# A change to a kernel

A Trainium2 kernel in raw Bass. Each change is traced through the code before it is run; then its result is given, and at the end why.

## The inputs

From the reference program:

~~~python
D_MODEL = 2048
BATCH = 1
SEQ = 256
DEPTH = 1
DEC_BATCH = 8
DEC_SEQ = 4
PAST_LEN = 256
PAGE_SIZE = 128
HEAD_DIM = 128
N_HEADS_TOTAL = D_MODEL // HEAD_DIM
N_HEADS_B = N_HEADS_TOTAL // 2
N_GROUPS_A = N_HEADS_TOTAL - N_HEADS_B
W_B = N_HEADS_B * HEAD_DIM
W_A = N_GROUPS_A * HEAD_DIM
D_MIX = W_A + W_B
CHUNK = 128
MOBA_BLOCK = 256
MOBA_TOPK = 3
MOBA_GATHER_ROWS = 64
NUM_BUCKETS = 32
MAX_DISTANCE = 1024
CONV_W = 3
D_FF = ((8 * D_MODEL // 3 + 127) // 128) * 128
ALPHA = (2 * DEPTH) ** 0.25
BETA = (8 * DEPTH) ** -0.25
LN_EPS = 1e-5
NEG_INF = -1e30
kernel_name = 'hymba_gmlp_moba_convffn_decoder_step'
_drawn_inputs = setup_inputs
def setup_inputs(seed: int = 0) -> dict:
    key = jax.random.key(seed)
    ks = jax.random.split(key, 32)
    f32 = jnp.float32
    n_pages = PAST_LEN // PAGE_SIZE
    n_used = DEC_BATCH * n_pages
    n_phys = n_used + max(1, n_used // 4)
    def nrm(k, shape, s):
        return jax.random.normal(k, shape, f32) * s
    page_table = jax.random.permutation(ks[0], n_phys)[:n_used].reshape(DEC_BATCH, n_pages).astype(jnp.int32)
    return {
        'x_prompt': nrm(ks[1], (BATCH, SEQ, D_MODEL), 1.0),
        'x_sample': nrm(ks[2], (DEC_BATCH, DEC_SEQ, D_MODEL), 1.0),
        'cache_k': nrm(ks[3], (DEPTH, n_phys, PAGE_SIZE, N_HEADS_B, HEAD_DIM), 1.0),
        'cache_v': nrm(ks[4], (DEPTH, n_phys, PAGE_SIZE, N_HEADS_B, HEAD_DIM), 1.0),
        'state_ffn_conv': nrm(ks[5], (DEPTH, DEC_BATCH, CONV_W - 1, 2 * D_FF), 1.0),
        'page_table': page_table,
        'c_prompt': nrm(ks[6], (BATCH, D_MODEL), 1.0),
        'c_sample': nrm(ks[7], (DEC_BATCH, D_MODEL), 1.0),
        'w_ada': nrm(ks[8], (DEPTH, D_MODEL, 6 * D_MODEL), 0.5 * D_MODEL ** -0.5),
        'b_ada': nrm(ks[9], (DEPTH, 6 * D_MODEL), 0.02),
        'w_in': nrm(ks[10], (DEPTH, D_MODEL, 3 * W_B + 2 * W_A), D_MODEL ** -0.5),
        'ln_sgu_g': 1.0 + nrm(ks[11], (DEPTH, W_A), 0.1),
        'ln_sgu_b': nrm(ks[12], (DEPTH, W_A), 0.02),
        'w_s': nrm(ks[13], (DEPTH, N_GROUPS_A, CHUNK, CHUNK), CHUNK ** -0.5),
        'b_s': 1.0 + nrm(ks[14], (DEPTH, N_GROUPS_A, CHUNK), 0.1),
        'rel_bias': nrm(ks[15], (NUM_BUCKETS, N_HEADS_B), 0.5),
        'norm_a_g': 1.0 + nrm(ks[16], (DEPTH, W_A), 0.1),
        'norm_b_g': 1.0 + nrm(ks[17], (DEPTH, W_B), 0.1),
        'w_out': nrm(ks[18], (DEPTH, D_MIX, D_MODEL), BETA * D_MIX ** -0.5),
        'ln1_g': 1.0 + nrm(ks[19], (DEPTH, D_MODEL), 0.1),
        'ln1_b': nrm(ks[20], (DEPTH, D_MODEL), 0.02),
        'w_up': nrm(ks[21], (DEPTH, D_MODEL, 2 * D_FF), D_MODEL ** -0.5),
        'w_conv': nrm(ks[22], (DEPTH, CONV_W, 2 * D_FF), CONV_W ** -0.5),
        'b_conv': nrm(ks[23], (DEPTH, 2 * D_FF), 0.02),
        'w_down': nrm(ks[24], (DEPTH, D_FF, D_MODEL), BETA * D_FF ** -0.5),
        'ln2_g': 1.0 + nrm(ks[25], (DEPTH, D_MODEL), 0.1),
        'ln2_b': nrm(ks[26], (DEPTH, D_MODEL), 0.02),
    }
def setup_inputs(seed=0):
    import zlib
    import numpy as np
    out = dict(_drawn_inputs(seed))
    spreads = {}
    factors = {'ln_sgu_b': 2.905,
     'b_s': 6.115,
     'norm_a_g': 5.522,
     'norm_b_g': 5.584,
     'ln1_b': 2.878,
     'b_conv': 8.0,
     'ln2_b': 2.907}
    for name, (base, spread) in spreads.items():
        noise = np.random.default_rng([zlib.crc32(name.encode()), seed]).standard_normal(out[name].shape)
        drawn = base * np.exp(spread * noise) if base else spread * noise
        out[name] = __import__('jax').numpy.asarray(drawn.astype(out[name].dtype))
    for name, factor in factors.items():
        out[name] = (out[name] * factor).astype(out[name].dtype)
    return out
~~~

## The kernel

This version passes the check below. Parts that the changes do not touch are left out, as marked.

~~~python
import math
from contextlib import ExitStack
import concourse.bass as bass
import numpy as np
from concourse import mybir
F32 = mybir.dt.float32
F32R = mybir.dt.float32r
I32 = mybir.dt.int32
ALU = mybir.AluOpType
ACT = mybir.ActivationFunctionType
AX = mybir.AxisListType
P = 128
D = 2048
# ... lines 14 to 21 left out
KT = D // P
# ... lines 23 to 34 left out
RING = 4
# ... lines 36 to 44 left out
TD_IN, TD_OUT = 0, 3 * 40
TD_UP = [3 * 48, 3 * 60, 3 * 72]
# ... lines 47 to 54 stand in the diff
C_ID, C_TRI, C_M32, C_MP, C_MN, C_BD = 0, 128, 256, 512, 544, 576
C_ALL = 608
# ... lines 57 to 80 left out
class Steps:
    def __init__(self, eng, sem):
        self.eng, self.sem, self.n, self.it, self.per, self.start = eng, sem, 0, None, 0, 0
    def link(self, ins):
        self.n += 1
        ins.then_inc(self.sem, 1)
        self.eng.wait_ge(self.sem, self.n if self.it is None else self.it * self.per + self.n)
    def enter(self, it, per):
        self.it, self.per, self.start = it, per, self.n
    def leave(self, iterations):
        assert self.n - self.start == self.per, (self.n - self.start, self.per)
        self.n += self.per * (iterations - 1)
        self.it = None
def decoder_layer_program(nc, io, n_phys):
    with ExitStack() as ctx:
        base = (nc.sbuf_base + 31) // 32 * 32
        ctx.enter_context(nc.sbuf_tensor("arena", [P, SBUF_BYTES // 4], F32))
        top = 0
        def place(name, shape, dt=F32, over=None):
            nonlocal top
            size = (4 * int(np.prod(shape[1:])) + 31) // 32 * 32
            offset = top if over is None else over
            if over is None:
# ... lines 104 to 106 left out
        T = KT * ROWS
        xT, _ = place("xT", [P, T])
        hH, o_h = place("hH", [P, T], F32R)
        hL, _ = place("hL", [P, T], F32R)
        modT, _ = place("modT", [P, 96 * MODS])
        vec, _ = place("vec", [P, V_ALL])
        cst, _ = place("cst", [P, C_ALL])
        ones, _ = place("ones", [P, P])
        cT, _ = place("cT", [P, KT * 32])
        raw, _ = place("raw", [P, RING * SLAB])
        wH, _ = place("wH", [P, RING * SLAB], F32R)
        wL, _ = place("wL", [P, RING * SLAB], F32R)
        ada, _ = place("ada", [P, RING * 1024])
        adaS, _ = place("adaS", [P, 512])
        past, _ = place("past", [P, 2 * FT * 16])
        wsT, o_ws = place("wsT", [P, HEADS * P])
        bd, o_bd = place("bd", [SAMP, HEADS * SAMP])
        small, _ = place("small", [P, 160])
        cw, _ = place("cw", [P, 16])
        pages, _ = place("pages", [1, 16], I32)
        S4, o_s4 = place("S4", [P, 4 * ROWS])
        RN, _ = place("RN", [P, 2 * ROWS], over=o_s4)
# ... lines 129 to 134 left out
        mix, _ = place("mix", [P, 32 * ROWS], F32R, over=o_proj)
        H32, _ = place("H32", [P, 4 * ROWS], over=o_v)
        hot, _ = place("hot", [BUCKETS + 1, REL_N], over=o_vn)
        rbias, _ = place("rbias", [BUCKETS + 1, HEADS], over=o_vn + 1568)
        bvec, _ = place("bvec", [HEADS, 2 * REL_N], over=o_vn + 1632)
        RR, _ = place("RR", [P, 2 * ROWS], over=o_vas)
        VA, _ = place("VA", [P, 2 * 1024], over=o_va)
        Tm, _ = place("Tm", [P, 2 * 512], over=o_s4)
        Lp, _ = place("Lp", [P, 2 * 384], over=o_va)
        Pp, _ = place("Pp", [P, 2 * 384], over=o_va + 3072)
        PTp, _ = place("PTp", [P, 2 * 384], over=o_va + 6144)
        TB, _ = place("TB", [P, HEADS * 256], over=o_h)
        BS, _ = place("BS", [P, 1024], over=o_h + 8192)
        Ls, _ = place("Ls", [P, 2 * ROWS], over=o_h + 8192)
        SBi, _ = place("SBi", [P, 2 * ROWS], over=o_h + 12288)
        E4, _ = place("E4", [P, 2 * TOK], over=o_h + 14592)
        Qm, _ = place("Qm", [P, 2 * 256], over=o_h + 14624)
        PTs, _ = place("PTs", [P, 4 * P], over=o_h + 16672)
        PN, _ = place("PN", [SAMP, 2 * P], over=o_h + 18720)
        KV, _ = place("KV", [P, 2 * 2048], over=o_h + 20480)
        SG, _ = place("SG", [P, 1024], over=o_h + 28672)
        SH, _ = place("SH", [P, 1024], over=o_h + 32768)
        PTm, _ = place("PTm", [P, 2 * 512], over=o_ws)
        OS, _ = place("OS", [P, 2 * P], over=o_bd)
        top = region
        ffH, _ = place("ffH", [P, 16 * ROWS], F32R)
        ffL, _ = place("ffL", [P, 16 * ROWS], F32R)
        U, _ = place("U", [P, 4 * UW])
        CV, o_cv = place("CV", [P, 4 * CW])
        SA, o_sa = place("SA", [P, 2 * CW])
        Ff, _ = place("Ff", [P, 2 * ROWS])
        E, _ = place("E", [P, 2 * FT * 18])
        DG, _ = place("DG", [P, 6 * P], over=o_cv)
        H2, _ = place("H2", [P, 4 * ROWS], over=o_sa)
        ps = ctx.enter_context(nc.psum_tensor("ps", [P, 8, 512], F32))
        bias_rows = nc.dram_tensor("bias_rows", [2 * HEADS, REL_N], F32, kind="Internal").ap()
        ident = cst[:, C_ID:C_ID + P]
        def sem(name):
            return ctx.enter_context(nc.semaphore(name))
# ... lines 174 to 179 left out
        ada_used = sem("ada_used")
        bank_full = [sem(f"bank_full{i}") for i in range(8)]
# ... lines 182 to 186 left out
        adaS_ready = sem("adaS_ready")
# ... lines 188 to 208 left out
        JOBS = {}
        def take(pe, job, bank, it=0, per=0):
            if taken[bank]:
                pe.wait_ge(bank_free[bank], taken[bank] + it * per)
            JOBS[job] = (bank, done[bank], taken[bank], per)
            taken[bank] += 1
            return ps[:, bank, :]
        def fill(ins, job):
            done[JOBS[job][0]] += 1
            ins.then_inc(bank_full[JOBS[job][0]], 1)
        def filled(eng, job, it=0):
            bank, n, _, per = JOBS[job]
            eng.wait_ge(bank_full[bank], n + 1 + it * per)
            return ps[:, bank, :]
        def release(ins, job):
            ins.then_inc(bank_free[JOBS[job][0]], 1)
        def released(eng, job, it=0):
            bank, _, n, per = JOBS[job]
            eng.wait_ge(bank_free[bank], n + 1 + it * per)
# ... lines 228 to 254 left out
        def _(pe):
            def products(s, i, rhs_hi, rhs_lo, banks, first, last, ktiles=2, taking=None):
                pe.wait_ge(split_done, s + 1)
                n = len(banks)
                for kk in range(ktiles):
                    for t in range(n):
                        w = (i % RING) * SLAB + (kk * n + t) * P
                        start, stop = first and kk == 0, last and kk == ktiles - 1
                        if start:
                            taking(t)
                        out = ps[:, banks[t], 0:ROWS]
# ... lines 266 to 272 left out
            def ada_slab(a, slot, turn, k, copies, bank=6):
                if k == 0 and not (isinstance(copies, int) and copies == 0):
                    pe.wait_ge(adaS_ready, copies)
                pe.wait_ge(ada_in[slot], turn * 16 + 16)
                for c in range(4):
                    o = slot * 1024 + 256 * c
# ... lines 279 to 287 stand in the diff
            pe.wait_ge(small_in, 16 * 2)
            pe.wait_ge(bias_in, 32)
            b = take(pe, "bias", 5)
            fill(nc.tensor.matmul(b[0:HEADS, 0:REL_N], rbias[:, :], hot[:, :], start=True, stop=True), "bias")
            pe.wait_ge(c_silu, 1)
            for k in range(ADA_STEPS):
                ada_slab(k, k % RING, k // RING, k, 0)
            ada_turn(0, ("turn", 0))
            def w_in_quarter(kg, it, loop):
                pe.wait_ge(h_ready, kg + 1)
                for i in range(IN_STEPS):
                    g, half = divmod(i, 2)
                    banks = [(4 * g + t) % 5 for t in range(4)]
                    def rhs(src):
                        def at(kk):
                            if loop:
                                return src[:, bass.ds((kg * 4 + 2 * half + kk) * ROWS, ROWS)]
                            return tile(src, kg * 4 + 2 * half + kk)
                        return at
# ... lines 307 to 317 stand in the diff
                taken[bank] += 2 * 8
# ... lines 319 to 329 stand in the diff
                    job, n = ("v", r, hg), P if r < 2 else SAMP
                    b = take(pe, job, 3 * hg + r)
                    for h in range(4):
                        mm = nc.tensor.transpose(b[0:n, h * P:(h + 1) * P], tile(proj, 16 + 4 * hg + h, r * P, r * P + n), ident)
                    fill(mm, job)
            pe.wait_ge(gelu_ready, 1)
            for r in range(3):
                for hg in range(2):
                    job, n = ("va", r, hg), P if r < 2 else SAMP
                    b = take(pe, job, 3 * hg + r)
# ... lines 340 to 346 stand in the diff
                    job = ("gate", c, gg)
                    b = take(pe, job, 2 * c + gg)
                    for g in range(4 * gg, 4 * gg + 4):
# ... lines 350 to 364 stand in the diff
                mm = nc.tensor.matmul(b[32 * hq:32 * hq + 32, hh * SAMP:(hh + 1) * SAMP], tile(proj, h, SEQ, ROWS),
                                      tile(proj, 8 + h, SEQ, ROWS), start=True, stop=True)
            fill(mm, "S new")
            take(pe, "S past 0", 6)
            take(pe, "S past 1", 7)
            def scores(h):
                b = take(pe, ("S", h), h % 2)
                q, k = lambda lo, hi: tile(proj, h, lo, hi), lambda lo, hi: tile(proj, 8 + h, lo, hi)
                nc.tensor.matmul(b[:, 0:P], q(0, P), k(0, P), start=True, stop=True)
                fill(nc.tensor.matmul(b[:, P:3 * P], q(P, 2 * P), k(0, 2 * P), start=True, stop=True), ("S", h))
            def past_scores(n):
                pe.wait_ge(kv_in[n % 2], 32 * (n // 2 + 1))
                pe.wait_ge(qm_ready, n + 1)
                for h in range(HEADS):
                    hh, hq = divmod(h, 4)
                    keys = KV[:, (n % 2) * 2048:(n % 2 + 1) * 2048].rearrange("p (g h c) -> p g h c", g=PAGES, h=HEADS)[:, :, h, :]
                    mm = nc.tensor.matmul(ps[32 * hq:32 * hq + 32, 6 + hh, 0:PAST], Qm[:, (n % 2) * 256 + h * 32:(n % 2) * 256 + (h + 1) * 32],
                                          keys, start=(n == 0), stop=(n == NSEQ - 1))
                mm.then_inc(kv_used, 1)
            def sum_squares(a, bank):
                pe.wait_ge(sq_ready, a + 1)
                job, k0 = ("sum a", 16) if a == 0 else ("sum b", 8)
                b = take(pe, job, bank)
                for k in range(8):
                    mm = nc.tensor.matmul(b[:, 0:ROWS], ones[:, :], tile(proj, k0 + k), start=(k == 0), stop=(k == 7))
                fill(mm, job)
            scores(0)
            for h in range(HEADS):
# ... lines 393 to 407 stand in the diff
                fill(nc.tensor.matmul(b[:, P:2 * P], Vrm[:, 1024 + h * P:1024 + (h + 1) * P], PTp[:, o + 2 * P:o + 3 * P],
                                      start=False, stop=True), ("PV", h))
            def out_slabs(first, last):
                for n in range(first, last):
                    g, j = divmod(n, 4)
                    if g == 0:
# ... lines 414 to 420 stand in the diff
                for kt in range(2):
                    mm = nc.tensor.transpose(b[:, (2 * hh + kt) * P:(2 * hh + kt + 1) * P], Ls[:, hh * ROWS + kt * P:hh * ROWS + (kt + 1) * P], ident)
            fill(mm, "s PT")
            b = take(pe, "s PN", 5)
# ... lines 425 to 427 left out
            take(pe, "O 0", 0)
            take(pe, "O 1", 1)
            for n in range(NSEQ):
                pe.wait_ge(kv_in[n % 2], 32 * (4 + n // 2 + 1))
                pe.wait_ge(ptm_ready, n + 1)
                for kt in range(2):
                    for h in range(HEADS):
                        hh, hq = divmod(h, 4)
                        o = (n % 2) * 512 + ((2 * hh + kt) * 4 + hq) * 32
                        mm = nc.tensor.matmul(ps[32 * hq:32 * hq + 32, hh, 0:P], PTm[:, o:o + 32],
# ... lines 438 to 440 left out
                if n:
                    out_slabs(1 + n, 2 + n)
            released(pe, "s PN")
            for h in range(HEADS):
                hh, hq = divmod(h, 4)
                mm = nc.tensor.matmul(ps[32 * hq:32 * hq + 32, hh, 0:P], PN[0:SAMP, hh * P + 32 * hq:hh * P + 32 * hq + 32],
# ... lines 447 to 450 left out
            out_slabs(9, 11)
            released(pe, "O 0")
            released(pe, "O 1")
            b = take(pe, "OT", 4)
            nc.tensor.transpose(b[:, 0:P], OS[:, 0:P], ident)
            fill(nc.tensor.transpose(b[:, P:2 * P], OS[:, P:2 * P], ident), "OT")
            out_slabs(11, 13)
            sum_squares(1, 5)
            out_slabs(13, 16)
            def turn_rows(g, ln):
                pe.wait_ge(s4_ready, 4 * ln + g + 1)
                for r, bank in enumerate((4, 5, 7)):
                    n = P if r < 2 else SAMP
                    b = take(pe, ("rows", ln, g, r), bank)
# ... lines 465 to 467 left out
            def spread_rows(ln):
                pe.wait_ge(diag_ready, ln + 1)
                for j in range(2):
                    b = take(pe, ("ln", ln, j), 4 + j)
# ... lines 472 to 476 left out
            for g in range(4):
                for j in range(4):
                    if g == 0:
                        pe.wait_ge(m_split, 8 + 2 * j + 2)
                    products(S_OUT + 16 + 4 * g + j, j, lambda kk: mix_hi(8 + 2 * j + kk), lambda kk: mix_lo(8 + 2 * j + kk),
                             range(4), j == 0, j == 3, taking=lambda t: take(pe, ("out", g, t), t))
# ... lines 483 to 486 left out
            def up_group(s, i0, job, it, per, halves=2, units=None):
                banks = [0, 1, 2, 3] if halves == 2 else [0, 2]
                for j in range(8):
                    pe.wait_ge(h2_ready, j // 2 + 1)
                    products(s + j, i0 + j, lambda kk: tile(hH, 2 * j + kk), lambda kk: tile(hL, 2 * j + kk),
# ... lines 492 to 498 stand in the diff
            for ph in range(3):
                if ph == 0:
# ... lines 501 to 507 stand in the diff
                    with pe.Fori(0, 4) as g:
                        up_group(g * 8 + S_UP[0] + 32, 0, ("up", 0, "c"), g, 1)
                    after_loop(range(4), 1, 4)
                else:
                    with pe.Fori(0, UP_GROUPS[ph]) as g:
                        up_group(g * 8 + S_UP[ph], 0, ("up", ph), g, 1)
                    after_loop(range(4), 1, UP_GROUPS[ph])
                if ph == 2:
                    up_group(S_UP[2] + 40, 0, ("up tail",), 0, 0, halves=1)
                if ph < 2:
                    with pe.Fori(0, 4) as g:
                        for j in range(8):
                            pe.wait_ge(ff_ready, GROUPS_BEFORE[ph] + j + 1)
                            products(g * 8 + S_DN[ph] + j, j, lambda kk: tile(ffH, 2 * j + kk), lambda kk: tile(ffL, 2 * j + kk),
                                     range(4), j == 0, j == 7, taking=lambda t: take(pe, ("down", ph, t), t, g, 1))
                    after_loop(range(4), 1, 4)
                else:
                    for g in range(4):
                        for j in range(6):
                            if g == 0:
                                pe.wait_ge(ff_ready, GROUPS_BEFORE[2] + j + 1)
                            products(S_DN[2] + 6 * g + j, 6 * g + j, lambda kk: tile(ffH, 2 * j + kk),
                                     lambda kk: tile(ffL, 2 * j + kk), range(4), j == 0, j == 5, ktiles=2 if j < 5 else 1,
                                     taking=lambda t: take(pe, ("down", 2, g, t), t))
# ... lines 532 to 536 left out
        def _(sp):
# ... lines 538 to 542 left out
            def load_ada(a, slot):
                if not isinstance(a, int) or a >= RING:
                    sp.wait_ge(ada_used, a - RING + 1)
                src = io["w_ada"][bass.ds(a, 1), :, :].rearrange("a p c -> (a p) c") if not isinstance(a, int) else io["w_ada"][a, :, :]
                sp.dma_start(ada[:, slot * 1024:(slot + 1) * 1024], src).then_inc(ada_in[slot], 16)
            for k in range(ADA_STEPS):
                if k >= 13:
                    load(k - 13, io["w_in"], k - 13, k - 13)
                load_ada(k, k % RING)
            load(AHEAD, io["w_in"], AHEAD, AHEAD)
            with sp.Fori(0, 3) as kg:
                for i in range(1, IN_STEPS + 1):
                    if i <= ADA_STEPS:
                        for a in (2 * i - 2, 2 * i - 1):
                            load_ada(kg * 32 + (A_IN + a), a % RING)
                    s = kg * IN_STEPS + (i + AHEAD)
# ... lines 559 to 573 stand in the diff
                load(S_UP[0] + j, io["w_up"], j, j)
            with sp.Fori(0, 2) as u:
                for i in range(16):
                    load(u * 16 + (S_UP[0] + i + AHEAD), io["w_up"], u * 16 + (i + AHEAD), (i + AHEAD) % RING)
                    load_ada(u * 16 + (A_UP + i), i % RING)
# ... lines 579 to 599 left out
        def _(act):
            def eps_col(i):
                return small[:, 140 + i:141 + i]
            def hi(s, n4, slot, cols=SLAB):
# ... lines 604 to 606 left out
                o = slot * SLAB
                nc.scalar.activation(wH[:, o:o + cols], raw[:, o:o + cols], ACT.Copy).then_inc(hi_done, 1)
# ... lines 609 to 619 stand in the diff
            act.dma_start(cT[:, :], io["cT"][:, :]).then_inc(c_in, 16)
            act.dma_start(xT[:, 0:4 * ROWS], io["xT"][:, 0:4 * ROWS]).then_inc(x_in, 16)
# ... lines 622 to 626 left out
            ada_copy(0, A_IN)
            h_hi(0)
            hi_ahead(0, 0, 0)
            with act.Fori(0, 3) as kg:
                for i in range(1, IN_STEPS + 1):
                    hi_ahead(kg * IN_STEPS, kg * 5, i)
                    if i == ADA_STEPS + 1:
                        h_hi(kg + 1)
                    if i == ADA_STEPS:
                        ada_copy(kg + 1, kg * 32 + (A_IN + 32), parts=2)
# ... lines 637 to 643 stand in the diff
                nc.scalar.activation(v, v, ACT.Gelu_apprx_tanh).then_inc(gelu_ready, 1)
            for hg in range(2):
                for r in range(2):
                    b = filled(act, ("v", r, hg))
                    release(nc.scalar.activation(Vrm[:, r * 1024 + hg * 512:r * 1024 + (hg + 1) * 512], b, ACT.Copy), ("v", r, hg))
# ... lines 649 to 655 left out
                b = filled(act, job)
                release(nc.scalar.activation(RR[:, a * ROWS:(a + 1) * ROWS], b[:, 0:ROWS], ACT.Sqrt, scale=1.0 / 1024, bias=eps_col(0)), job)
# ... lines 658 to 664 stand in the diff
                    act.wait_ge(logit_ready, h + 1)
                    o = (h % 2) * 384
# ... lines 667 to 670 left out
                if h:
# ... lines 672 to 674 left out
                    release(nc.scalar.activation(PTp[:, o:o + 384], b[:, 0:384], ACT.Copy), ("PT", g))
                    b = filled(act, ("PV", g))
                    release(nc.scalar.activation(tile(proj, g, 0, SEQ), b[:, 0:SEQ], ACT.Copy), ("PV", g))
                if h == 1:
                    root(0)
                if 4 <= h < 8:
                    mix_hi_at(2 * h - 8)
# ... lines 682 to 687 stand in the diff
                                         bias=small[:, 58 + hh:59 + hh], accum_out=small[:, 60 + hh:61 + hh])
            e.then_inc(s_exp, 1)
# ... lines 690 to 692 left out
            release(nc.scalar.activation(PTs[:, :], b, ACT.Copy), "s PT")
# ... lines 694 to 696 left out
            release(nc.scalar.activation(tiles(proj, 0, 8, SEQ, ROWS), b[:, 0:256].rearrange("p (h c) -> p h c", h=8), ACT.Copy), "OT")
# ... lines 698 to 709 left out
            def copy_sum(g, ln):
                act.wait_ge(s4_ready, 4 * ln + g + 1)
                nc.scalar.activation(tiles(xT, 4 * g, 4), tiles(S4, 0, 4), ACT.Copy).then_inc(s4_copied, 1)
# ... lines 713 to 717 left out
            def normalise(ln, scale_at, bias_at):
# ... lines 719 to 722 left out
                release(nc.scalar.activation(RN[:, 0:ROWS], b[:, 0:ROWS], ACT.Copy), ("ln", ln, 0))
# ... lines 724 to 734 left out
            for b4 in range(4):
# ... lines 736 to 738 left out
                for t in range(4):
                    s, c = (SC2 + 4 * b4 + t) * MODS, (SH2 + 4 * b4 + t) * MODS
# ... lines 741 to 745 left out
                nc.scalar.activation(tiles(hH, 4 * b4, 4), tiles(H2, 0, 4), ACT.Copy).then_inc(h2H, 1)
                affine(b4)
            def up_rows(G, job, it, s_last, td, halves=2):
# ... lines 749 to 752 left out
                for n, t in enumerate(banks):
# ... lines 754 to 758 left out
                    nc.scalar.activation(U[:, o + 2:o + 2 + SEQ], ps[:, t, 0:SEQ], ACT.Copy)
                    release(nc.scalar.activation(spread(U[:, o + SEQ + 4:o + SEQ + 5], [TOK + 2, NSEQ], [1, TOK]),
                                                 ps[:, t, SEQ:ROWS].rearrange("p (n t) -> p n t", t=TOK), ACT.Copy), (job, t))
            def up_silu(G, gg, halves=2):
# ... lines 763 to 766 left out
                nc.scalar.activation(tiles(ffH, gg * 2, halves), tiles(Ff, 0, halves), ACT.Copy).then_inc(ffH_ready, 1)
            for ph in range(3):
                s0, td, G0 = S_UP[ph], TD_UP[ph], GROUPS_BEFORE[ph]
                if ph == 0:
                    with act.Fori(0, 2) as u:
# ... lines 772 to 778 stand in the diff
                            if i % 8 == 0:
                                up_silu(u * 2 + half, u * 2 + half)
                    s1, count, G1st, job, td = s0 + 32, 4, 4, ("up", 0, "c"), td + 12
                else:
                    s1, count, G1st, job = s0, UP_GROUPS[ph], G0, ("up", ph)
# ... lines 784 to 790 left out
                if ph == 2:
                    for i in range(1, 9):
                        s = S_UP[2] + 40 + i + AHEAD
                        if i == 8:
                            up_rows(G0 + 5, ("up tail",), 0, S_UP[2] + 47, td + 15, halves=1)
# ... lines 796 to 818 left out
        def _(dve):
# ... lines 820 to 825 left out
            def mod_finish(job, bases, it=0, gate=False):
                def entries(t, base_tile, n, at=0):
                    if isinstance(base_tile, int):
                        return t[:, at + base_tile * n:at + (base_tile + 4) * n]
                    return t[:, bass.ds(base_tile * n + at, 4 * n)]
                b = filled(dve, job, it)
                for q, base_tile in enumerate(bases):
                    src = spread(b[:, 64 * (q % 2) + 256 * (q // 2):64 * (q % 2) + 256 * (q // 2) + 1], [32, 2], [P, 2], [1, MODS])
                    ins = vec_tt(spread(entries(modT, base_tile, MODS), [2 * MODS, 2], [MODS, 2], [1, MODS]), src,
                                 spread(entries(vec, base_tile, 1, V_ADA), [2, 2], [1, 2], [0, MODS]), ALU.add)
                release(ins, job)
                released(dve, job, it)
                if gate:
                    for base_tile in bases:
                        v = entries(modT, base_tile, MODS)
                        ins = vec_ts(v, v, 1.0 / ALPHA, None, ALU.mult)
                    steps.link(ins)
# ... lines 843 to 849 left out
            def h_lo(kg):
                dve.wait_ge(hH_ready, kg + 1)
                vec_tt(tiles(hL, kg * 4, 4), tiles(H32, 0, 4), tiles(hH, kg * 4, 4).bitcast(F32), ALU.subtract).then_inc(h_ready, 1)
            for bank in range(5):
                dve.sem_inc(bank_free[bank], 1)
# ... lines 855 to 861 left out
            for scale_at in (V_ADA + 16, V_ADA + SC2):
# ... lines 863 to 869 left out
            mod_finish(("turn", 0), (0, 16))
# ... lines 871 to 875 left out
            def w_in_quarter(kg, it, loop):
                for i in range(1, IN_STEPS + 1):
                    if i % 2 == 0:
                        lo(kg * IN_STEPS + (i + AHEAD), (i + AHEAD) % RING)
                    if i == ADA_STEPS + 2 and loop:
                        h_lo(kg + 1)
                    if i % 2:
                        g = i // 2
                        for t in range(4):
                            if t < 3:
                                dve.wait_ge(tile_done, kg * 30 + (TD_IN + 3 * g + t + 1))
                            else:
                                dve.wait_ge(used, kg * IN_STEPS + (i + 1))
                            k = 4 * g + t
                            release(vec_tt(tile(proj, k), ps[:, k % 5, 0:ROWS], tile(proj, k), ALU.add), ("in", loop, k))
                        lo(kg * IN_STEPS + (i + AHEAD), (i + AHEAD) % RING)
                    if i == ADA_STEPS:
                        if loop:
# ... lines 894 to 900 stand in the diff
                w_in_quarter(kg, kg, True)
                steps.leave(3)
# ... lines 903 to 910 left out
            for hg in range(2):
                b = filled(dve, ("v", 2, hg))
                release(nc.vector.tensor_copy(Vn[:, hg * 512:(hg + 1) * 512], b[0:SAMP, :]), ("v", 2, hg))
            for r in range(3):
                n = P if r < 2 else SAMP
                for hg in range(2):
                    b = filled(dve, ("va", r, hg))
                    ins = nc.vector.bn_stats(small[0:n, 12 * r + 6 * hg:12 * r + 6 * hg + 6], b[0:n, :])
# ... lines 919 to 923 left out
            for r in range(3):
                n = P if r < 2 else SAMP
                dst = VA[:, r * 1024:(r + 1) * 1024] if r < 2 else VAs[:, :]
                for hg in range(2):
                    b = filled(dve, ("va", r, hg))
                    ins = vec_ts(dst[:, hg * 512:(hg + 1) * 512], b[0:n, :], small[0:n, 36 + 2 * r:37 + 2 * r],
                                 small[0:n, 42 + r:43 + r], ALU.subtract, ALU.mult)
                    release(ins, ("va", r, hg))
# ... lines 932 to 935 left out
            for c in range(2):
                for gg in range(2):
                    b = filled(dve, ("gate", c, gg))
                    release(vec_tt(Tm[:, gg * 512:(gg + 1) * 512], b, BS[:, gg * 512:(gg + 1) * 512], ALU.add), ("gate", c, gg))
                for gg in range(2):
                    released(dve, ("gate", c, gg))
                    u = tiles(proj, 24 + 4 * gg, 4, c * P, (c + 1) * P)
                    ins = vec_tt(u, u, Tm[:, gg * 512:(gg + 1) * 512].rearrange("p (g t) -> p g t", g=4), ALU.mult)
                steps.link(ins)
            b = filled(dve, "gate decode")
            release(vec_tt(spread(Tm[:, 0:1], [SAMP, HEADS], [TOK, NSEQ], [1, TOK]), spread(b[:, 0:1], [SAMP, HEADS], [TOK, NSEQ], [1, TOK]),
                           spread(BS[:, 0:1], [P, HEADS], [0, NSEQ], [1, TOK]), ALU.add), "gate decode")
            released(dve, "gate decode")
# ... lines 949 to 961 left out
            own_queries(1)
            steps.link(vec_tt(sbn, sbn, spread(cst[:, C_MN:C_MN + 1], [0, 2], [TOK, NSEQ], [1, TOK]), ALU.add))
# ... lines 964 to 970 stand in the diff
                return spread(vec[:, at:at + KT], [1, KT], [0, MODS])
            def fold_norm():
                steps.link(vec_tt(all_mods(0), all_mods(SC2), columns(V_B1), ALU.mult))
                vec_tt(all_mods(SH2), all_mods(SH2), all_mods(0), ALU.add)
                steps.link(vec_tt(all_mods(SC2), all_mods(SC2), columns(V_G1), ALU.mult))
# ... lines 976 to 1016 left out
            for hh in range(2):
                release(vec_stt(Ls[:, hh * ROWS:hh * ROWS + PAST], ps[:, 6 + hh, 0:PAST], SCALE, SBi[:, hh * ROWS:hh * ROWS + PAST],
# ... lines 1019 to 1024 stand in the diff
                ins = vec_ts(Ls[:, hh * ROWS:(hh + 1) * ROWS], Ls[:, hh * ROWS:(hh + 1) * ROWS], small[:, 60 + hh:61 + hh], None, ALU.mult)
# ... lines 1026 to 1033 left out
            def accumulate_out(g):
                for t, bank in enumerate(OUT_BANKS):
                    tile_filled(t, TD_OUT + 3 * g, S_OUT + 4 * g + 3)
                    n, x = G1 + 4 * g + t, tile(xT, 4 * g + t, 0, SEQ)
                    vec_tt(by_seq(tiles(S4, t, 1, SEQ, ROWS), 1), by_seq(ps[:, bank:bank + 1, SEQ:ROWS], 1), mods(n, 1)[1], ALU.mult)
                    release(vec_stt(x, ps[:, bank, 0:SEQ], modT[:, n * MODS:n * MODS + 1], x, ALU.mult, ALU.add), ("out a", g, t))
# ... lines 1040 to 1080 left out
            def residual(g, ln, job, gate_tile, td, s_last):
                if ln or g:
                    dve.wait_ge(s4_copied, 4 * ln + g)
                for t in range(4):
                    tile_filled(t, td, s_last)
                    n = gate_tile + 4 * g + t
                    vec_tt(by_seq(tiles(S4, t, 1, SEQ, ROWS), 1), by_seq(ps[:, t:t + 1, SEQ:ROWS], 1), mods(n, 1)[1], ALU.mult)
# ... lines 1088 to 1241 left out
        def _(pool):
# ... lines 1243 to 1290 left out
            def group(G, job, it, halves=2):
                pool.wait_ge(conv_ready, G * 2 + 2)
                for pair, first in ((0, G * 2), (1, G * 2 + FT)):
                    copy(spread(U[:, 2 * pair * UW + SEQ + 2:2 * pair * UW + SEQ + 3], [UW, halves], [TOK + 2, NSEQ], [1, 2]),
                         spread(flat(past, first, 16, halves), [16, halves], [2, NSEQ], [1, 2]))
                    ins = copy(cw[:, 8 * pair:8 * pair + 4 * halves], flat(taps, first, 4, halves))
                ins.then_inc(past_ready, 1)
                for pair, first in ((0, G * 2), (1, G * 2 + FT)):
                    for t in range(2 * pair, 2 * pair + halves):
                        released(pool, (job, t), it)
                    e = flat(E, first, 18, halves)
# ... lines 1302 to 1307 left out
            with pool.Fori(0, 2) as u:
                group(u * 2, ("up", 0, "a"), u)
                group(u * 2 + 1, ("up", 0, "b"), u)
            with pool.Fori(0, 4) as g:
                group(g + 4, ("up", 0, "c"), g)
            for ph in (1, 2):
                with pool.Fori(0, UP_GROUPS[ph]) as g:
                    group(g + GROUPS_BEFORE[ph], ("up", ph), g)
            group(GROUPS_BEFORE[2] + 5, ("up tail",), 0, 1)
# ... lines 1317 to 1328 left out
def kernel(**inputs):
# ... lines 1330 to 1337 left out
    w_in = a["w_in"][0].reshape(KT, P, D_IN, P)
    w_in_s = f(np.stack([w_in[4 * kg + 2 * half:4 * kg + 2 * half + 2, :, 4 * g:4 * g + 4].transpose(1, 0, 2, 3).reshape(P, -1)
                         for kg in range(4) for g in range(IN_GROUPS) for half in range(2)]))
# ... lines 1341 to 1347 left out
    up_tiles = [[16 * ph + 2 * gg, 16 * ph + 2 * gg + 1, FT + 16 * ph + 2 * gg, FT + 16 * ph + 2 * gg + 1]
                for ph in range(3) for gg in range(UP_GROUPS[ph])]
# ... lines 1350 to 1355 left out
    w_ada = a["w_ada"][0]
    units = [[slice(512 * u, 512 * u + 512), slice(D + 512 * u, D + 512 * u + 512)] for u in range(4)] + \
# ... lines 1358 to 1364 stand in the diff
    col = lambda v: v.reshape(-1, P).T
    taps = np.concatenate([a["w_conv"][0], a["b_conv"]], 0).reshape(4, 2 * FT, P).transpose(2, 1, 0).reshape(P, -1)
# ... lines 1367 to 1374 left out
    arrays = {
        "xT": rows_t(a["x_prompt"], a["x_sample"]),
        "cT": f(c.T.reshape(KT, P, 32).transpose(1, 0, 2).reshape(P, -1)),
# ... lines 1378 to 1388 left out
    outs = {"yT": [P, KT * ROWS], "kvT": [P, 16 * ROWS], "va": [SAMP, 1024], "tails": [P, 2 * FT * 18]}
# ... lines 1390 to 1397 left out
    y_p, y_s = rows_of(np.asarray(r["yT"]), KT)
# ... lines 1399 to 1407 left out
~~~

## The check

Each version is built for the chip and then run in the instruction-level simulator with its race detector on. The run must end, and the outputs must be finite and agree with the reference within bounds. A version can fail by a data race, a semaphore race, a deadlock, NaN or inf, wrong values, a read of memory that it has not written, or a refusal by the build. The simulator fills memory that was never written with NaN and refuses most reads of bytes that still belong to an earlier tile. The race detector takes semaphore waits and drains, with what follows from them, as order. Queue order serves between TensorE's matmuls and transposes, except in the row-tile case below; on another engine it does not order a compute instruction's write after an earlier compute instruction's read, whatever the distance. It also counts as data races, when nothing orders them, two engines on one PSUM bank and 32-partition quadrant, reads included; two matmuls from different row tiles of one tiling mode into one bank and quadrant; and two Pool instructions in which different Q7 cores both read or both write the same 16 partitions, the cores being counted from each operand's start partition. A wait on an engine's compute instruction covers its earlier compute instructions. Most reads of SBUF or PSUM bytes last written under another tensor's name are refused, padding included.

## Change 1, to the kernel above

~~~diff
--- before.py
+++ after.py
@@ -47,8 +47,9 @@
 TD_DN = [3 * 56, 3 * 68, 3 * 77 + 1]
 GROUPS_BEFORE = [0, 8, 16]
 ADA_STEPS = 16
-ADA_PAIRS = [(1, 6), (2, 7), (3, 8), (4, 5)]
-A_IN, A_MID, A_UP = 16, 144, 160
+ADA_PAIRS = [(1, 6), (2, 7), (3, 8)]
+ADA_SINGLES = [9, 4, 5, 10, 11]
+A_IN, A_LAST, A_GATE, A_UP = 16, 112, 128, 160
 G1, SH2, SC2, G2 = 32, 48, 64, 80
 V_ADA, V_G1, V_B1, V_NA, V_NB, V_G2, V_B2, V_CONV = 0, 96, 112, 128, 136, 144, 160, 176
 V_ALL = V_CONV + 4 * 2 * FT
@@ -279,9 +280,9 @@
                     mm = nc.tensor.matmul(ps[32 * c:32 * c + 32, bank, 0:256], cT[:, 32 * k:32 * k + 32],
                                           ada[:, o:o + 256], start=(k == 0), stop=(k == ADA_STEPS - 1))
                 mm.then_inc(ada_used, 1)
-            def ada_turn(copies, job, it=0, per=0, parts=1):
+            def ada_turn(copies, job, it=0, per=0, parts=1, bank=7):
                 pe.wait_ge(adaS_ready, copies + 1)
-                b = take(pe, job, 7, it, per)
+                b = take(pe, job, bank, it, per)
                 for j in range(2 * parts):
                     mm = nc.tensor.transpose(b[:, j * P:(j + 1) * P], adaS[:, j * P:(j + 1) * P], ident)
                 fill(mm, job)
@@ -307,11 +308,14 @@
                     products(kg * IN_STEPS + i, i, rhs(hH), rhs(hL), banks, half == 0, half == 1,
                              taking=lambda t: take(pe, ("in", loop, 4 * g + t), banks[t], it, 8))
                     if i < ADA_STEPS:
-                        for part in range(2):
-                            a = 2 * i + part
-                            ada_slab(kg * 32 + (A_IN + a), a % RING, kg * 8 + (A_IN + a) // RING, i, kg + 1, 5 + part)
+                        if loop:
+                            for part in range(2):
+                                a = 2 * i + part
+                                ada_slab(kg * 32 + (A_IN + a), a % RING, kg * 8 + (A_IN + a) // RING, i, kg + 1, 5 + part)
+                        else:
+                            ada_slab(A_LAST + i, i % RING, (A_LAST + i) // RING, i, 4)
                     if i == ADA_STEPS:
-                        ada_turn(kg + 1, ("turn in", loop), it, 1, parts=2)
+                        ada_turn(kg + 1, ("turn in", loop), it, 1, parts=2 if loop else 1)
             with pe.Fori(0, 3) as kg:
                 w_in_quarter(kg, kg, True)
             for bank in range(5):
@@ -319,11 +323,10 @@
             taken[7] += 2
             done[7] += 2
             w_in_quarter(3, 0, False)
-            slabs = iter(range(ADA_STEPS))
-            def ada_slabs(n):
-                for _ in range(n):
-                    k = next(slabs)
-                    ada_slab(A_MID + k, k % RING, (A_MID + k) // RING, k, 5)
+            def ada_slabs(unit, first, last):
+                for k in range(first, last):
+                    a = A_GATE + ADA_STEPS * (unit - 4) + k
+                    ada_slab(a, k % RING, a // RING, k, unit + 1, 6 if unit == 4 else 5)
             pe.wait_ge(proj_ready, 1)
             for hg in range(2):
                 for r in range(3):
@@ -340,7 +343,7 @@
                     for h in range(4):
                         mm = nc.tensor.transpose(b[0:n, h * P:(h + 1) * P], tile(proj, 32 + 4 * hg + h, r * P, r * P + n), ident)
                     fill(mm, job)
-                    ada_slabs(1)
+                    ada_slabs(4, 3 * hg + r, 3 * hg + r + 1)
             for c in range(2):
                 pe.wait_ge(va_ready, c + 1)
                 for gg in range(2):
@@ -350,15 +353,15 @@
                         mm = nc.tensor.matmul(b[:, (g % 4) * P:(g % 4 + 1) * P], VA[:, c * 1024 + g * P:c * 1024 + (g + 1) * P],
                                               wsT[:, g * P:(g + 1) * P], start=True, stop=True)
                     fill(mm, job)
-                    ada_slabs(2)
+                    ada_slabs(4, 6 + 4 * c + 2 * gg, 8 + 4 * c + 2 * gg)
             pe.wait_ge(va_ready, 3)
             b = take(pe, "gate decode", 4)
             for g in range(HEADS):
                 mm = nc.tensor.matmul(b[:, g * SAMP:(g + 1) * SAMP], VAs[0:SAMP, g * P:(g + 1) * P],
                                       bd[0:SAMP, g * SAMP:(g + 1) * SAMP], start=True, stop=True)
             fill(mm, "gate decode")
-            ada_slabs(2)
-            ada_turn(5, ("turn", 9))
+            ada_slabs(4, 14, 16)
+            ada_turn(5, ("turn", 4))
             b = take(pe, "S new", 3)
             for h in range(HEADS):
                 hh, hq = divmod(h, 4)
@@ -393,15 +396,16 @@
                 if h + 1 < HEADS:
                     scores(h + 1)
                 if h == 1:
-                    sum_squares(0, 5)
+                    sum_squares(0, 4)
                 past_scores(h)
+                ada_slabs(5, 2 * h, 2 * h + 2)
                 pe.wait_ge(prob_ready, h + 1)
                 b = take(pe, ("PT", h), 2 + h % 2)
                 for j in range(3):
                     o = (h % 2) * 384 + j * P
                     mm = nc.tensor.transpose(b[:, j * P:(j + 1) * P], Pp[:, o:o + P], ident)
                 fill(mm, ("PT", h))
-                b = take(pe, ("PV", h), 4 + h % 2)
+                b = take(pe, ("PV", h), 4)
                 released(pe, ("PT", h))
                 o = (h % 2) * 384
                 nc.tensor.matmul(b[:, 0:2 * P], Vrm[:, h * P:(h + 1) * P], PTp[:, o:o + 2 * P], start=True, stop=False)
@@ -414,7 +418,9 @@
                         pe.wait_ge(m_split, 2 * j + 2)
                     products(S_OUT + n, n, lambda kk: mix_hi(2 * j + kk), lambda kk: mix_lo(2 * j + kk), OUT_BANKS, j == 0, j == 3,
                              taking=lambda t: take(pe, ("out a", g, t), OUT_BANKS[t]))
-            out_slabs(0, 2)
+            out_slabs(0, 1)
+            ada_turn(6, ("turn", 5), bank=4)
+            out_slabs(1, 2)
             pe.wait_ge(s_prob, 1)
             b = take(pe, "s PT", 4)
             for hh in range(2):
@@ -492,7 +498,7 @@
                              banks, j == 0, j == 7, taking=lambda t: take(pe, (job, banks[t]), banks[t], it, per))
                     if units is not None:
                         k = i0 + j
-                        ada_slab(units * 16 + (A_UP + k), k % RING, units * 4 + (A_UP + k) // RING, k, units + 6)
+                        ada_slab(units * 16 + (A_UP + k), k % RING, units * 4 + (A_UP + k) // RING, k, units + 7)
             def after_loop(banks, per, iterations):
                 for bank in banks:
                     taken[bank] += per * (iterations - 1)
@@ -501,7 +507,7 @@
                     with pe.Fori(0, 2) as u:
                         up_group(u * 16 + S_UP[0], 0, ("up", 0, "a"), u, 2, units=u)
                         up_group(u * 16 + S_UP[0] + 8, 8, ("up", 0, "b"), u, 2, units=u)
-                        ada_turn(u + 6, ("turn up",), u, 1)
+                        ada_turn(u + 7, ("turn up",), u, 1)
                     after_loop(range(4), 2, 2)
                     after_loop([7], 1, 2)
                     done[7] += 1
@@ -559,15 +565,14 @@
                     load(s, io["w_in"], s, (i + AHEAD) % RING)
             for i in range(1, IN_STEPS + 1):
                 if i <= ADA_STEPS:
-                    for a in (2 * i - 2, 2 * i - 1):
-                        load_ada(A_IN + 96 + a, a % RING)
+                    load_ada(A_LAST + i - 1, (i - 1) % RING)
                 s = 3 * IN_STEPS + i + AHEAD
                 if s < S_OUT:
                     load(s, io["w_in"], s, s % RING)
                 else:
                     load(s, io["w_out"], s - S_OUT, s % RING)
-            for k in range(ADA_STEPS):
-                load_ada(A_MID + k, k % RING)
+            for k in range(2 * ADA_STEPS):
+                load_ada(A_GATE + k, k % RING)
             for s in range(S_OUT + 4, S_UP[0]):
                 load(s, io["w_out"], s - S_OUT, s % RING)
             for j in range(3):
@@ -609,11 +614,11 @@
             def hi_ahead(s0, n0, i, end=None, cols=SLAB):
                 j = i + AHEAD
                 hi(s0 + j, n0 + j // RING, j % RING, cols)
-            def ada_copy(copies, upto, parts=1, rows_turned=0):
+            def ada_copy(copies, upto, parts=1, bank=6, turned=None):
                 act.wait_ge(ada_used, upto)
                 if not isinstance(copies, int) or copies > 0:
-                    act.wait_ge(bank_full[7], copies + rows_turned)
-                nc.scalar.activation(adaS[:, 0:256 * parts].rearrange("p (a c) -> p a c", a=parts), ps[:, 7 - parts:7, 0:256], ACT.Copy).then_inc(adaS_ready, 1)
+                    act.wait_ge(bank_full[7], copies if turned is None else turned)
+                nc.scalar.activation(adaS[:, 0:256 * parts].rearrange("p (a c) -> p a c", a=parts), ps[:, bank + 1 - parts:bank + 1, 0:256], ACT.Copy).then_inc(adaS_ready, 1)
             def h_hi(kg):
                 act.wait_ge(h32_ready, kg + 1)
                 nc.scalar.activation(tiles(hH, kg * 4, 4), tiles(H32, 0, 4), ACT.Copy).then_inc(hH_ready, 1)
@@ -637,7 +642,7 @@
             for i in range(1, IN_STEPS + 1):
                 hi_ahead(3 * IN_STEPS, 15, i)
                 if i == ADA_STEPS:
-                    ada_copy(4, A_MID, parts=2)
+                    ada_copy(4, A_GATE)
             act.wait_ge(proj_ready, 1)
             for k in (32, 24):
                 v = proj[:, k * ROWS:(k + 8) * ROWS]
@@ -658,7 +663,7 @@
             def mix_hi_at(k):
                 act.wait_ge(m_ready, k // 4 + 1)
                 nc.scalar.activation(mix_hi(k), mixed(k), ACT.Copy, scale=vec[:, V_NA + k:V_NA + k + 1]).then_inc(mH_ready, 1)
-            ada_copy(5, A_UP)
+            ada_copy(5, A_GATE + 16)
             act.wait_ge(va_stored, 16)
             for h in range(HEADS + 1):
                 if h < HEADS:
@@ -682,6 +687,7 @@
                     mix_hi_at(2 * h - 7)
             def out_step(n):
                 hi_ahead(S_OUT, S_OUT // 4, n)
+            ada_copy(6, A_UP, bank=5)
             act.wait_ge(s_logit, 1)
             for hh in range(2):
                 e = nc.scalar.activation(Ls[:, hh * ROWS:(hh + 1) * ROWS], Ls[:, hh * ROWS:(hh + 1) * ROWS], ACT.Exp,
@@ -772,7 +778,7 @@
                         for i in range(1, 17):
                             half = i // 8 - 1
                             if i == 16:
-                                ada_copy(u + 6, u * 16 + (A_UP + 16), rows_turned=4)
+                                ada_copy(u + 7, u * 16 + (A_UP + 16), turned=u + JOBS[("turn up",)][1])
                             if i % 8 == 0:
                                 up_rows(u * 2 + half, ("up", 0, "ab"[half]), u, u * 16 + (s0 + i - 1), u * 6 + (td + 3 * half))
                             hi_ahead(u * 16 + s0, u * 4 + s0 // 4, i)
@@ -894,7 +900,7 @@
                             mod_finish(("turn in", loop), (kg * 4 + 4, kg * 4 + 20, kg * 8 + SH2, kg * 8 + (SH2 + 4)), it)
                             modulate(H32, xT, kg * 4 + 20, kg * 4 + 4, kg * 4 + 4, h32_ready)
                         else:
-                            mod_finish(("turn in", loop), (G1, G1 + 4, G1 + 8, G1 + 12), it, gate=True)
+                            mod_finish(("turn in", loop), (SC2 + 8, SC2 + 12), it)
             lo(AHEAD, AHEAD)
             with dve.Fori(0, 3) as kg:
                 steps.enter(kg, 1)
@@ -964,7 +970,7 @@
             b = filled(dve, "S new")
             release(vec_stt(spread(Ls[:, PAST:PAST + 1], [ROWS, 2], [1, SAMP]), spread(b[:, 0:1], [SAMP, 2], [1, SAMP]), SCALE,
                             spread(SBi[:, PAST:PAST + 1], [ROWS, 2], [1, SAMP]), ALU.mult, ALU.add), "S new")
-            mod_finish(("turn", 9), (SC2 + 8, SC2 + 12))
+            mod_finish(("turn", 4), (G1, G1 + 4), gate=True)
             def all_mods(k):
                 return modT[:, k * MODS:(k + KT) * MODS].rearrange("p (k c) -> p k c", k=KT)
             def columns(at):
@@ -1019,6 +1025,7 @@
                                 ALU.mult, ALU.add), f"S past {hh}")
             released(dve, "S past 1")
             nc.vector.tensor_reduce(small[:, 58:60], Ls[:, :].rearrange("p (a c) -> p a c", a=2), AX.X, ALU.max, negate=True).then_inc(s_logit, 1)
+            mod_finish(("turn", 5), (G1 + 8, G1 + 12), gate=True)
             dve.wait_ge(s_exp, 1)
             steps.link(nc.vector.reciprocal(small[:, 60:62], small[:, 60:62]))
             for hh in range(2):
@@ -1358,7 +1365,7 @@
             [[slice(2 * D + 1024 * w, 2 * D + 1024 * w + 1024)] for w in range(8)]
     ada_of = lambda u, k: np.concatenate([w_ada[tile_of(k), c] for c in units[u]], 1)
     order = [(0, k) for k in range(KT)] + [(u, k) for pair in ADA_PAIRS for k in range(KT) for u in pair] + \
-            [(u, k) for u in (9, 10, 11) for k in range(KT)]
+            [(u, k) for u in ADA_SINGLES for k in range(KT)]
     w_ada_s = f(np.stack([ada_of(u, k) for u, k in order]))
     c = np.zeros((32, D), np.float32)
     c[:1], c[1:MODS] = a["c_prompt"], a["c_sample"]
~~~

### Trace

1. Hunks in order.
 - Constants: `ADA_PAIRS` loses (4, 5). `ADA_SINGLES = [9, 4, 5, 10, 11]`. `A_LAST` is 112, `A_GATE` 128, `A_UP` stays 160.
 - `ada_turn` gains `bank=7`.
 - Last w_in quarter: one slab per step into bank 6, turn with `parts=1`.
 - `ada_slabs(unit, first, last)` takes explicit k; unit 4 uses bank 6, unit 5 bank 5.
 - The va loop calls `ada_slabs(4, 3 * hg + r, 3 * hg + r + 1)`; the gate loops and gate decode cover k 6 to 15; the turn is renamed ("turn", 4).
 - Head loop: sum a moves to bank 4, unit 5 slabs are added, every PV goes to bank 4.
 - `out_slabs(0, 1)`, turn 5 in bank 4, `out_slabs(1, 2)`.
 - Up phase: copy counts shift by one.
 - SP: one load per step in the last quarter, then 32 gate loads.
 - ACT: `ada_copy` gains `bank` and `turned`; a copy 6 is added.
 - DVE: `mod_finish` bases regrouped. Host: order list.

2. Unit numbering. Host order is unit 0 (slabs 0-15), pairs (16-111), 9 (112-127), 4 (128-143), 5 (144-159), 10 and 11 (160-191). Units 4 and 5 are columns 2D to 3D, the G1 tiles; unit 9 is the second half of SC2. The DVE bases `(SC2 + 8, SC2 + 12)`, `(G1, G1 + 4)` and `(G1 + 8, G1 + 12)` match, so the placement agrees.

3. Counts of `adaS_ready`: copy 0 gives 1, the three loop copies give 4, copy 4 gives 5, copy 5 gives 6, copy 6 gives 7. `ada_turn(4)` waits 5, turn 5 waits 6, turn 6 waits 7, and the up turns wait 8 and 9. `ada_used` thresholds are 128, 144, 160, 176 and 192, equal to the slab totals. These agree.

4. Is `adaS` overwritten while transposes still read it? Copy 4 waits `bank_full[7]` at 4 (turn 0 plus three loop turns), copy 5 at 5, copy 6 at 6, which is the fill of ("turn", 4). For the up copy, `turned=u + JOBS[("turn up",)][1]` is the exact fill count of bank 7. Turn 5 fills bank 4, but the ("rows", 0, g, 2) jobs fill bank 7 later on PE, and a wait on a later PE instruction covers it.

5. Does unit 5 in bank 5 meet another user without a `take`? The last reader there is DVE on ("va", 2, 1), which feeds `VAs`; `pe.wait_ge(va_ready, 3)` precedes gate decode. The increment's own lines are left out. Sum a and PV leave bank 5, and "s PN" is issued after `ada_turn(6, ...)`, which waits for copy 6 out of bank 5. The bank is clean on the printed lines.

6. Can PV and sum a sharing bank 4 deadlock? At h=1 PE takes sum a and waits for PV 0. ACT at h=1 runs exp 1, copies PT 0 and PV 0, and only then runs `root(0)`. PV 1 then waits for root 0. At a middle head, PV h waits for PV h-1, copied at ACT iteration h after exp h. At h=7 ACT iteration 8 frees PV 7 before turn 5. No cycle is seen.

7. Turn 5 on DVE sits before `dve.wait_ge(s_exp, 1)`. PE reaches it after `out_slabs(0, 1)`, which needs `m_split` at 2 and free `OUT_BANKS`. The S past releases come before on DVE. The producer of `m_split` is left out, so nothing is concluded here.

8. Last-quarter loads: `load_ada(A_LAST + i - 1, (i - 1) % RING)` against `ada_slab(A_LAST + i, i % RING, ...)`. Slab 112 goes to slot 0, 113 to slot 1, and PE reads them in that order. The load of 116 waits `ada_used` 113, after 112 has been read. This closes.

9. Does the va loop read unit 4 in load order? The loop is `for r in range(3): for hg in range(2):`, r outer. The call passes `3 * hg + r`. By hand: (0,0) gives 0, (0,1) gives 3, (1,0) gives 1, (1,1) gives 4, (2,0) gives 2, (2,1) gives 5. PE therefore reads slabs 128, 131, 129, 132, 130, 133. The old iterator gave 0 to 5 in order. The formula would be sequential only with hg outer, as in the v loop above.

10. SP loads `A_GATE + k` in order, guarded by `sp.wait_ge(ada_used, a - RING + 1)`. That count stands for "the slab four earlier has been read" only when reading is sequential. Slab 132 (slot 0) waits 129: one slab of unit 4 used, and that is 128 in slot 0, so it is sound. Slab 133 (slot 1) waits 130: two used, but those are 128 and 131. Slot 1 still holds slab 129, which PE reads third. The DMA write of `ada[:, 1024:2048]` by slab 133 is ordered by nothing after the PE read of slab 129.

11. Could another wait order them? PE's read of 129 waits `ada_in[1]` at (129 // 4) * 16 + 16 = 528, which only bounds it from below; slab 133 makes 544. SP has no other wait between those loads in `load_ada`. Nothing makes SP wait for the third read.

12. Slab 134 (slot 2) waits 131, after reads of 128, 131 and 129, while slab 130 in slot 2 is read fifth, so the same overlap occurs again. Slab 135 (slot 3) waits 132, and slab 131 was read second, which is sound. The later k, 6 to 15, are sequential.

13. Does the order stall anything? Slab 131 loads once `ada_used` is 128, before any unit 4 read, and 132 after one read. There is no deadlock. Accumulation starts with k=0 and stops at k=15, so the permutation alone would leave the sum intact.

14. A side effect: SP may issue 133 without knowing that PE has read slab 129. If the newer data wins, G1 is wrong.

15. Weighing: the unordered DMA write to slot 1 against PE's read of slab 129 exists on every schedule, since no wait links them, and a detector working by order sees it whatever the timing. The wrong G1 values follow from the same overlap but depend on timing or come later. The forecast is a data race in `ada`, met in the va loop.

Verdict before the run: it fails with a data race (chance of passing: 4 in 100).

### Result

The version failed with a data race.

~~~text
RaceCondition: Single-core race (core 0)
WRITE(ada_60) without proper synchronization with prior op READ(ada_60) which is PE instruction #2494, but this WRITE is only synchronized with PE instructions through #2489. The current op is SDMA packets on HWDGE queue of SP (qSPDynamicHW) engines 0,1,2,3,4,5,6,7,8,9,10,11,12,13,14,15 (#217 on engine 0).
Prior Instruction I-1740 :  PE Matmult wait:S[ada_in1]>=528 out=[dt.float32@ps_set+3072:[[4096, 32], [1, 256]]] in=[dt.float32@ada_60_set+1024:[[4096, 128], [1, 256]], dt.float32@cT_56_set+32:[[512, 128], [1, 32]]] start_tensor_calc=False stop_tensor_calc=False tile_size=(128, 32) tile_position=(0, 0) 
Current Instruction I-6359 :  SP DMACopy wait:S[ada_used]>=130 out=[dt.float32@ada_60_set+1024:[[4096, 128], [1, 1024]]] in=[dt.float32@w_ada_set+17432576:[[1024, 128], [1, 1024]]] queue=qSPDynamicHW mode=Copy oob_is_err=True cce_op=AluOpType.bypass single_packet=False ant_dge_precooked=True  update:S[ada_in1]+=16
~~~

## Trying a fix

Steps 9 to 11 found this fault: slab 133's load into `ada_in1`'s slot waits `ada_used` 130, covering PE only through #2489, while slab 129's read is #2494. The repair tried restores read order 0 to 5; changing the va call's index alone does so.

~~~diff
--- before.py
+++ after.py
@@ -344,5 +344,5 @@
                         mm = nc.tensor.transpose(b[0:n, h * P:(h + 1) * P], tile(proj, 32 + 4 * hg + h, r * P, r * P + n), ident)
                     fill(mm, job)
-                    ada_slabs(4, 3 * hg + r, 3 * hg + r + 1)
+                    ada_slabs(4, 2 * r + hg, 2 * r + hg + 1)
             for c in range(2):
                 pe.wait_ge(va_ready, c + 1)
~~~

With r outer and hg inner, `2 * r + hg` gives 0 to 5, and the gate loops continue at 6, so each load's `ada_used` count again covers the slab four earlier. No count or space changes. The remaining risk is a fault the first one hid: unit 5 in bank 5, the shared bank 4, or turn 5 on DVE between left-out lines. The printed waits for these close, so a pass is likely. Chance of passing: 85 in 100.

The patched version passed the check.

The pass confirms that the race in `ada` is gone; the patched version was not run on a chip. The patch cures the fault by restoring load order, adds no wait and gives up no part of the change. "The printed waits for these close" is too strong: the increments of `va_ready` and the producer of `m_split` stand in left-out lines, so that part was a guess, which the pass agrees with.

## Why change 1 failed

The rule comes from the code: in `load_ada` the wait `a - RING + 1` is a bare count, and it shows for every load that the slot's old slab has been read only if PE reads slabs in load order. In another order single loads may still be sound, as those of slabs 132 and 135 were. Before the change, `next(slabs)` kept that order under any loop nest.

A chip is exposed too: the SP queue and PE are independent, and DMA may overwrite weights before or during the read, giving wrong G1.

The trace in hindsight. The forecast was right, by the right cause. Steps 9 to 11 decided it. The overlap of slab 134 with slab 130 (step 12) is not in the message; the patched version does not have it, since it reads in load order. Its pass also agrees with the closings of steps 4 to 6 under the checker. Step 5 leaned on an unprinted `va_ready` increment, and step 7 left the `m_split` producer open.

To carry over. When a ring slot is freed by a count of slabs used, and a change replaces a running iterator by an index formula, unroll the actual loop nest and check that the consumer still takes slabs in load order.
